# A change to a kernel

A Trainium2 kernel in Tile. Each change is traced through the code before it is run; then its result is given, and at the end why.

## The inputs

From the reference program:

~~~python
D_MODEL = 1024
BATCH = 1
SEQ = 1024
DEPTH = 1
DEC_BATCH = 8
DEC_SEQ = 16
PAST_LEN = 256
CHUNK = 64
EPS = 1e-6
MLA_HEADS = 16
QK_NOPE = 64
QK_ROPE = 32
V_HEAD = 64
Q_LORA = 384
KV_LORA = 256
ROPE_THETA = 10000.0
MLA_SCALE = (QK_NOPE + QK_ROPE) ** -0.5
Q_BLOCK = 128
GM_CHUNK = 128
GM_GROUPS = 8
GM_WIDTH = 1024
GM_GROUP_DIM = GM_WIDTH // GM_GROUPS
N_MEM = 256
MEM_HEADS = 4
MEM_HEAD_DIM = 128
MEM_SCALE = MEM_HEAD_DIM ** -0.5
PEER_HEADS = 8
N_KEYS = 128
N_EXPERTS = N_KEYS * N_KEYS
PEER_TOPK = 16
PEER_QDIM = 256
PEER_HALF = PEER_QDIM // 2
PEER_BLOCK = 128
IN_TOTAL = Q_LORA + KV_LORA + QK_ROPE + 2 * GM_WIDTH + 2 * D_MODEL
kernel_name = 'hybrid_mla_gmlp_peer_stream_step'
~~~

The reference program's inputs, by name, type and shape:

~~~text
x_prompt: float32 [1, 1024, 1024]
x_sample: float32 [8, 16, 1024]
cache_mla_ckv: float32 [1, 8, 256, 256]
cache_mla_krope: float32 [1, 8, 256, 32]
cache_mem_k: float32 [1, 8, 256, 4, 128]
cache_mem_v: float32 [1, 8, 256, 4, 128]
mem_prompt: float32 [1, 256, 1024]
g_mix: float32 [1, 1024]
w_in: float32 [1, 1024, 4768]
g_q_lat: float32 [1, 384]
w_uq: float32 [1, 384, 1536]
g_qn: float32 [1, 64]
g_qr: float32 [1, 32]
g_kv_lat: float32 [1, 256]
g_kr: float32 [1, 32]
w_uk: float32 [1, 256, 1024]
w_uv: float32 [1, 256, 1024]
g_kn: float32 [1, 64]
w_oa: float32 [1, 1024, 1024]
g_gm: float32 [1, 1024]
w_s: float32 [1, 8, 128, 128]
b_s: float32 [1, 8, 128]
w_ob: float32 [1, 1024, 1024]
w_o: float32 [1, 1024, 1024]
g_xattn: float32 [1, 1024]
g_mem: float32 [1, 1024]
w_cq: float32 [1, 1024, 512]
g_cq: float32 [1, 128]
w_ck: float32 [1, 1024, 512]
g_ck: float32 [1, 128]
w_cv: float32 [1, 1024, 512]
w_co: float32 [1, 512, 1024]
g_ffn: float32 [1, 1024]
w_pq: float32 [1, 1024, 2048]
sub_keys: float32 [1, 8, 2, 128, 128]
peer_u: float32 [1, 16384, 1024]
peer_v: float32 [1, 16384, 1024]
~~~

## The kernel

This version passes the check below. Parts that the changes do not touch are left out, as marked.

~~~python
from contextlib import ExitStack
import numpy as np
import concourse.bass as bass
import concourse.bacc as bacc
import concourse.tile as tile
from concourse import mybir
from concourse.bass_utils import run_bass_kernel_spmd
F32 = mybir.dt.float32
F32R = mybir.dt.float32r
BF = mybir.dt.bfloat16
I32 = mybir.dt.int32
U32 = mybir.dt.uint32
AF = mybir.ActivationFunctionType
ALU = mybir.AluOpType
AX = mybir.AxisListType
PSUM = bass.MemoryType.PSUM
DRAM = bass.MemoryType.DRAM
P = 128
D = 1024
SEQ = 1024
NST, STOK, PAST = 8, 16, 256
NTILE = 9
SAMPLE = 8
H = 16
QLAT, KVLAT, ROPE, NOPE, QKD, VH = 384, 256, 32, 64, 96, 64
MH, MD, NMEM = 4, 128, 256
EPS = 1e-6
MLA_SCALE = float(96 ** -0.5)
MEM_SCALE = float(128 ** -0.5)
NEG = -1e30
PAIRS = [(a, 16 // (a + 1)) for a in range(16)]
NCAND = sum(n for _, n in PAIRS)
DENSE = (3, 4, 5, 6)
SUPER = 4
GROUPS = [(0,), (1, 2), (3, 4, 5), (6, 7, 8)]
TMAX = 3 * P
DIAG = 24 + 8 * 32
LAG = 5
A4 = 10
PLAG = (0, 2, 3)
GATHER = 1456.0
ROUTE = 4000.0
DEFER = 6000.0
RPACE = True
NORM = True
POV = 'tr'
TAIL = 7000.0
SCATTER = 4000.0
HURRY = 1.0
BANDWIDTH = 360.0
ET = mybir.EngineType
MANUAL = ()
PACE = True
NOSYNC = mybir.DependencyInfo(mybir.DependencyClass.NoSync, mybir.DependencyReason.DATA)
def pack(w, ncol):
    k, n = w.shape
    return np.ascontiguousarray(w.reshape(k // P, P, n // ncol, ncol).transpose(2, 1, 0, 3))
def cols(v):
    return v.reshape(-1, P).T
def rope_tables():
    inv = (np.float32(10000.0) ** (-np.arange(16, dtype=np.float32) / np.float32(16))).astype(np.float32)
    pos = np.concatenate([np.arange(SEQ), np.tile(PAST + np.arange(STOK), NST)]).astype(np.float32)
    ang = (pos[:, None] * inv[None, :]).astype(np.float32).reshape(NTILE, P, 16).transpose(1, 0, 2)
    c, s = np.cos(ang).astype(np.float32), np.sin(ang).astype(np.float32)
    return np.concatenate([c, c], -1), np.concatenate([-s, s], -1)
def layout(i):
    f = {k: np.asarray(v)[0] if k not in ('x_prompt', 'x_sample', 'mem_prompt') else np.asarray(v)
         for k, v in i.items()}
    a = {}
    a['x'] = np.concatenate([f['x_prompt'].reshape(SEQ, D), f['x_sample'].reshape(P, D)], 0)
    a['mem'] = f['mem_prompt'].reshape(NMEM, D)
    past = f['cache_mla_ckv']
    a['past'] = np.concatenate([past.transpose(0, 2, 1).reshape(NST, 2, P, PAST).transpose(0, 2, 1, 3),
                                past.reshape(NST, 2, P, KVLAT).transpose(0, 2, 1, 3)], 2)
    a['kropeT'] = f['cache_mla_krope'].transpose(0, 2, 1)
    a['cmk'] = f['cache_mem_k'].transpose(2, 3, 0, 1)
    a['cmv'] = f['cache_mem_v'].reshape(NST, 2, P, MH, MD).transpose(3, 2, 0, 1, 4).reshape(MH, P, 16, MD)
    w = f['w_in']
    o = np.cumsum([0, QLAT, KVLAT + ROPE, D, D, D, D])
    a['w_cq_lat'] = w[:, o[0]:o[1]].reshape(2, 4, P, QLAT).transpose(0, 2, 1, 3)
    a['w_ckv'] = w[:, o[1]:o[2]].reshape(2, 4, P, KVLAT + ROPE).transpose(0, 2, 1, 3)
    a['w_zu'] = pack(w[:, o[2]:o[3]], 256)
    a['w_zv'] = pack(w[:, o[3]:o[4]], 256)
    a['w_ga'] = pack(w[:, o[4]:o[5]], 256)
    a['w_gb'] = pack(w[:, o[5]:o[6]], 256)
    uq = f['w_uq'].reshape(QLAT, H, QKD)
    a['w_uq'] = pack(np.concatenate([uq[:, :, :NOPE].reshape(QLAT, -1), uq[:, :, NOPE:].reshape(QLAT, -1)], 1), 512)
    a['w_uk'] = pack(f['w_uk'], 1024)
    a['w_ukT'] = f['w_uk'].reshape(KVLAT, 2, 8 * NOPE).transpose(1, 2, 0).reshape(2, 8, NOPE, KVLAT).transpose(0, 2, 1, 3)
    a['w_uv'] = pack(f['w_uv'], 1024)
    for n in ('w_oa', 'w_ob', 'w_o', 'w_pq', 'w_cq', 'w_ck', 'w_cv'):
        a[n] = pack(f[n], 256)
    a['w_co'] = pack(f['w_co'], 512)
    a['skT'] = f['sub_keys'].transpose(3, 0, 1, 2).reshape(P, 16, P)
    a['wsT'] = f['w_s'].transpose(2, 0, 1)
    a['bs'] = f['b_s'].reshape(1, 8, P)
    a['bs_s'] = np.tile(f['b_s'][:, None, :STOK], (1, NST, 1)).reshape(1, 8, P)
    a['gcol'] = np.concatenate([cols(f[n]) for n in ('g_mix', 'g_xattn', 'g_ffn', 'g_gm', 'g_mem', 'g_q_lat', 'g_cq')], 1)
    a['gqk'] = np.stack([f['g_qn'], f['g_kn']], 1)
    gq, gk = f['g_qr'], f['g_kr']
    sw = lambda v: np.concatenate([v[16:], v[:16]])
    a['grow'] = np.concatenate([gq, sw(gq), gk, sw(gk), f['g_kv_lat'], f['g_ck'], f['g_ffn'], f['g_gm']])[None]
    rc, rs = rope_tables()
    a['rope'] = np.stack([rc, rs], 1)
    ident = np.eye(P, dtype=np.float32)
    blk = np.where(np.arange(P)[:, None] // STOK == np.arange(P)[None] // STOK, 0.0, NEG).astype(np.float32)
    tril = (np.arange(P)[:, None] <= np.arange(P)[None]).astype(np.float32)
    iota = np.tile(np.arange(P, dtype=np.float32)[None], (P, 1))
    a['const'] = np.concatenate([ident, blk, tril, iota], 1)
    a['peer_u'], a['peer_v'] = f['peer_u'], f['peer_v']
    a['uT'] = f['peer_u'].reshape(P, P, 8, P).transpose(0, 3, 2, 1)
    return {k: np.ascontiguousarray(v) for k, v in a.items()}
OUTS = {'y': (SEQ + P, D), 'ckv': (SEQ + P, KVLAT), 'kr': (SEQ + P, ROPE), 'mk': (NMEM, MH * MD),
        'mv': (NMEM, MH * MD), 'vg': (P, D)}
def bc(ap, shape):
    return ap.to_broadcast(shape)
class Net:
    def __init__(self, ctx, tc, A, groups=GROUPS, peer=True, debug=None):
        self.tc, self.nc, self.A = tc, tc.nc, A
        self.groups, self.peer, self.debug = groups, peer, debug
        self.cp = self.pool(ctx, "const", 1)
        self.rt = self.pool(ctx, "experts", 4)
        self.gp = self.pool(ctx, "gather", LAG + 1)
        self.ps = self.pool(ctx, "psum", 2, space=PSUM)
        self.dr = self.pool(ctx, "dram", 1, space=DRAM)
        self.clock = self.gclock = self.rclock = self.tclock = 0.0
        self.busy, self.last = False, None
        self.routes, self.tails, self.ready, self.late = [], [], [], []
        self.stream = self.gathers()
        self.open = self.spread = 0
        self.hurry = 1.0
        self.sclock, self.scatters = 0.0, self.scatter()
    def pool(self, ctx, name, bufs, **k):
        return ctx.enter_context(self.tc.tile_pool(name=name, bufs=bufs, **k))
    def mm(self, out, lhsT, rhs, share=1, **k):
        n = 1
        for d in rhs.shape[1:]:
            n *= d
        self.clock += max(n, 128) * (0.43 if rhs.dtype == F32R else 1.69) / share
        i = self.nc.tensor.matmul(out, lhsT, rhs, **k)
        if self.busy:
            self.after(i)
        else:
            self.last = i
            self.pump()
    def after(self, i):
        if self.last is not None and PACE:
            self.tc.add_manual_dep(i.ins, self.last.ins.name, NOSYNC, reason="pace")
    def tr(self, out, in_):
        self.clock += 110
        i = self.nc.tensor.transpose(out, in_, self.ident)
        if self.busy:
            self.after(i)
    def pump(self):
        if self.busy:
            return
        self.busy = True
        while self.routes and self.rclock <= self.clock:
            self.step_route()
        while self.tails and self.tclock <= self.clock:
            self.step_tail()
        while self.sclock <= self.clock:
            t = next(self.scatters, None)
            if t is None:
                self.sclock = self.clock
                break
            self.sclock += t
        while self.gclock <= self.clock:
            t = next(self.stream)
            if t is None:
                self.gclock = self.clock
                break
            self.gclock += t
        self.busy = False
    def step_route(self):
        t = next(self.routes[0])
        if t is None:
            if not self.tails:
                self.tclock = self.rclock
            self.tails.append(self.routes.pop(0))
        else:
            self.rclock += t
    def step_tail(self):
        try:
            self.tclock += next(self.tails[0]) * self.hurry
        except StopIteration:
            self.tails.pop(0)
    def force_route(self):
        self.busy = True
        if self.routes:
            self.step_route()
            self.clock = max(self.clock, self.rclock)
        else:
            self.step_tail()
            self.clock = max(self.clock, self.tclock)
        self.busy = False
        self.pump()
    def finish_routes(self):
        while self.routes or self.tails:
            self.force_route()
    def finish_scatter(self):
        while self.spread < len(self.dense):
            self.busy = True
            t = next(self.scatters, None)
            self.busy = False
            if t is None and (self.routes or self.tails):
                self.force_route()
            elif t is not None:
                self.clock += t
                self.sclock = self.clock
                self.pump()
    def drain(self):
        self.busy = True
        while next(self.stream) is not None:
            pass
        self.busy = False
    def dma(self, out, in_):
        n = 4
        for d in out.shape:
            n *= d
        self.gclock += n / BANDWIDTH
        return self.nc.sync.dma_start(out, in_)
    store = dma
    def mid(self, name, n=1024):
        return self.a4.tile([P, 1024], F32, name=name, tag="a4")[:, :n]
    def spare(self, name):
        return self.sm.tile([P, 3 * TMAX], F32, name=name, tag="cqT", bufs=1)
    def small(self, name, n, tag, bufs):
        return self.sm.tile([P, n], F32, name=name, tag=tag, bufs=bufs)
    def psum(self, tag, name):
        if tag == "y":
            return self.ps.tile([P, 1024], F32, name=name, tag="y", bufs=1)
        return self.ps.tile([P, 512], F32, name=name, tag=tag, bufs=2)
    def weight(self, key, c):
        src = self.A[key][c]
        k, n = src.shape[1:]
        w = self.wp.tile([P, 2048], F32, name="w", tag="w")
        v = w[:, :k * n].rearrange("p (k n) -> p k n", k=k)
        self.dma(v, src)
        return v
    def rows(self, key, off, n):
        ap = self.A[key]
        return bass.AP(tensor=ap.tensor, offset=ap.offset + off, ap=[[0, P], [1, n]])
    def act_slot(self, name, T, k=8):
        t = self.act.tile([P, 8 * TMAX], F32, name=name, tag="act")
        return t[:, :k * T].rearrange("p (k t) -> p k t", k=k)
    def copy(self, out, in_, **k):
        self.nc.scalar.activation(out, in_, AF.Copy, **k)
    def rstd(self, ss, m):
        nc = self.nc
        r = self.small("rs", 48, "rstd", 6)[:, :m]
        nc.scalar.activation(r, ss, AF.Sqrt, bias=self.eps)
        nc.vector.reciprocal(r, r)
        return r
    def mmN(self, out, xT, i, w, k0=0, start=True, stop=True):
        K = w.shape[1]
        for k in range(K):
            self.mm(out, xT[:, k0 + k, i * P:(i + 1) * P], w[:, k, :],
                    start=start and k == 0, stop=stop and k == K - 1)
    def mmT(self, out, xT, w, nb):
        K = w.shape[1]
        for k in range(K):
            self.mm(out, w[:, k, nb * P:(nb + 1) * P], xT[:, k, :], start=k == 0, stop=k == K - 1)
    def transposes(self, src, parts, dst, scale=None):
        for c in range(0, len(src), 4):
            m = min(4, len(src) - c)
            pt = self.psum("tr", "pt")
            for k in range(m):
                self.tr(pt[:parts, k * P:k * P + P], src[c + k])
            o, s = dst[:, c:c + m, :], pt[:parts, :m * P].rearrange("p (k t) -> p k t", k=m)
            self.copy(o, s) if scale is None else self.copy(o, s, scale=scale)
    def flip(self, x, n):
        xt = x[:, :n * P].rearrange("p (k t) -> p k t", k=n)
        self.transposes([xt[:, k, :] for k in range(n)], P, xt)
        return xt
    def squares(self, ss, x):
        junk = self.mid("junk")
        self.nc.scalar.activation(junk, x, AF.Square, scale=1.0 / 32, accum_out=ss)
    def normT(self, xs, ss, gain, dst, spill=None):
        nc, n = self.nc, len(xs)
        r = self.rstd(ss[:, :n], n)
        for i, x in enumerate(xs):
# ... lines 283 to 286 left out
            for c in range(2):
                pt = self.psum("tr", "pt")
                for k in range(4):
                    self.tr(pt[:, k * P:k * P + P], xn[:, (4 * c + k) * P:(4 * c + k + 1) * P])
                nc.vector.tensor_tensor(dst[:, 4 * c:4 * c + 4, i * P:(i + 1) * P],
                                        pt.rearrange("p (k t) -> p k t", k=4),
                                        bc(gain[:, 4 * c:4 * c + 4, None], [P, 4, P]), op=ALU.mult)
    def head_squares(self, ss, src, heads, d):
        sq = self.mid("sq", heads * d).rearrange("p (h d) -> p h d", h=heads)
        self.nc.scalar.activation(sq, src, AF.Square, scale=float(d) ** -0.5)
        self.nc.vector.reduce_sum(ss, sq, axis=AX.X)
    def rotate(self, out, xn, t, which, heads):
        nc = self.nc
        cg, sg = self.rope[:, which, t, :], self.rope[:, which + 1, t, :]
        tmp = self.small("rtmp", 256, "rtmp", 1)[:, :heads * ROPE].rearrange("p (h r) -> p h r", h=heads)
        nc.vector.tensor_tensor(tmp[:, :, :16], xn[:, :, 16:], bc(sg[:, None, :16], [P, heads, 16]), op=ALU.mult)
        nc.vector.tensor_tensor(tmp[:, :, 16:], xn[:, :, :16], bc(sg[:, None, 16:], [P, heads, 16]), op=ALU.mult)
        nc.vector.tensor_tensor(out, xn, bc(cg[:, None, :], [P, heads, ROPE]), op=ALU.mult)
        nc.vector.tensor_tensor(out, out, tmp, op=ALU.add)
    def setup(self):
        nc, A, cp = self.nc, self.A, self.cp
        const = cp.tile([P, A['const'].shape[1]], F32, name="const")
        self.dma(const, A['const'])
        self.ident, self.blk = const[:, :P], const[:, P:2 * P]
        self.tril, self.iota = const[:, 2 * P:3 * P], const[:, 3 * P:]
        self.eps = cp.tile([P, 1], F32, name="eps")
        nc.vector.memset(self.eps, EPS)
        gcol = cp.tile([P, 44], F32, name="gcol")
# ... lines 315 to 318 left out
        grow = cp.tile([P, 512], F32, name="grow")
        self.dma(grow, self.rows('grow', 0, 512))
        self.g_kv, self.g_ck = grow[:, 128:384], grow[:, 384:512]
        gqk = cp.tile([P, 2], F32, name="gqk")
        self.dma(gqk[:NOPE], A['gqk'])
        self.one = cp.tile([P, 1], F32, name="one")
        nc.vector.memset(self.one, 1.0)
        self.gq = cp.tile([P, 1], F32, name="gq")
# ... lines 327 to 331 left out
        self.diag = cp.tile([P, 4, DIAG], F32, name="diag")
        nc.gpsimd.memset(self.diag, 0.0)
        dt = lambda name, shape: self.dr.tile(shape, F32, name=name)
# ... lines 335 to 340 left out
        self.ed = {t: self.dr.tile([P, 2, P], I32, name=f"ed{t}") for t in range(NTILE)}
        self.x2d = {t: dt(f"x2d{t}", [P, D]) for t in range(NTILE)}
        self.h3d = {t: dt(f"h3d{t}", [P, D]) for t in range(NTILE)}
    def rope_tables(self, tiles):
        n = len(tiles)
        raw = self.mid("rope", 2 * n * ROPE).rearrange("p (a t r) -> p a t r", a=2, t=n)
        self.dma(raw, self.A['rope'][:, :, tiles[0]:tiles[0] + n])
        self.rope = self.small("rope", 4 * 3 * ROPE, "rope", 1)[:, :4 * n * ROPE].rearrange("p (a t r) -> p a t r", a=4, t=n)
        for k in range(4):
            self.nc.vector.tensor_tensor(self.rope[:, k], raw[:, k % 2],
                                         bc(self.g_rope[:, None, 32 * k:32 * k + 32], [P, n, ROPE]), op=ALU.mult)
# ... lines 352 to 375 left out
    def heads_out(self, xas, dst, scale=None):
        for c, xa in enumerate(xas):
            xt = self.mid("xt").rearrange("p (h t) -> p h t", h=8)
            self.transposes([xa[:, h, :] for h in range(8)], QKD, xt[:QKD], scale=scale)
            self.store(dst[:, 8 * c:8 * c + 8], xt[:QKD])
    def key_squares(self, ss, ckT, wk):
        for c in range(2):
            pk = self.psum("mm", "pk")
            for k in range(2):
                self.mm(pk, ckT[:, k, :], wk[:, k, c * 512:(c + 1) * 512], start=k == 0, stop=k == 1)
            self.head_squares(ss[:, 8 * c:8 * c + 8], pk.rearrange("p (h d) -> p h d", h=8), 8, NOPE)
# ... lines 387 to 436 left out
    def inputs(self, tiles):
        ss = self.small("ssx", 4, "ss8", 4)
        xs = []
        for i, t in enumerate(tiles):
            x = self.mid("x")
            self.dma(x, self.A['x'][t * P:(t + 1) * P])
            self.squares(ss[:, i:i + 1], x)
            xs.append(x)
        return xs, ss
    def head(self, tiles, xs, ss):
        hT = self.act_slot("hT", P * len(tiles))
        self.normT(xs, ss, self.gc['mix'], hT)
        return hT
    def latents(self, tiles, hT):
        nc, n = self.nc, len(tiles)
        ss = self.small("ssl", 12, "ssl", 2)
        lat = [self.mid("lat", QLAT + KVLAT + ROPE) for _ in tiles]
# ... lines 454 to 465 left out
    def projections(self, tiles, hT, lat, r):
        nc, A = self.nc, self.A
        n, T = len(tiles), P * len(tiles)
        vgs = self.act_slot("vg", T)
        vg = [vgs.rearrange("p k t -> p (k t)")[:, i * D:(i + 1) * D] for i in range(n)]
        def zv(c):
            w = self.weight('w_zv', c)
            for i in range(n):
                pz = self.psum("mm", "pz")
                self.mmN(pz[:, :256], hT, i, w)
                nc.scalar.activation(vg[i][:, c * 256:(c + 1) * 256], pz[:, :256], AF.Gelu)
# ... lines 477 to 481 left out
        for i, t in enumerate(tiles):
            l = lat[i]
            cq, ck, kr = l[:, :384], l[:, 384:640], l[:, 640:672]
            nc.vector.tensor_scalar(cq, cq, r[:, 3 * i:3 * i + 1], None, op0=ALU.mult)
            pt = self.psum("tr", "pt")
            for k in range(3):
                self.tr(pt[:, k * P:(k + 1) * P], cq[:, k * P:(k + 1) * P])
            nc.vector.tensor_tensor(cqT[:, :, i * P:(i + 1) * P], pt[:, :384].rearrange("p (k t) -> p k t", k=3),
                                    bc(self.gc['q_lat'][:, :, None], [P, 3, P]), op=ALU.mult)
# ... lines 491 to 528 left out
        for i, t in enumerate(tiles):
            if t == SAMPLE:
# ... lines 531 to 534 left out
                self.store(self.own_t, co)
                pt = self.psum("tr", "pt")
                self.tr(pt[:ROPE, :P], krs[:, i, :])
                kt = self.small("krT", 256, "sk", 2)[:ROPE, :P]
                self.copy(kt, pt[:ROPE, :P])
# ... lines 540 to 555 left out
        for c in range(4):
            w = self.weight('w_zu', c)
            for b in range(2):
                pz = self.psum("mm", "pz")
                self.mmT(pz[:, :T], hT, w, b)
                nc.scalar.activation(uT[:, 2 * c + b, :], pz[:, :T], AF.Gelu)
        m = len([t for t in tiles if t != SAMPLE])
        if SAMPLE in tiles:
            i = tiles.index(SAMPLE)
# ... lines 565 to 597 left out
        for c in range(4):
            wg, wo = self.weight('w_gb', c), self.weight('w_ob', c)
            for b in range(2):
                pg, po = self.psum("mm", "pg"), self.psum("mm", "po")
                self.mmT(pg[:, :T], hT, wg, b)
                sg = self.small("sg", TMAX, "row", 2)[:, :T]
                nc.scalar.activation(sg, pg[:, :T], AF.Sigmoid)
                self.mmT(po[:, :T], uT, wo, b)
                nc.vector.tensor_tensor(bT[:, 2 * c + b, :], po[:, :T], sg, op=ALU.mult)
        sa = self.act_slot("sa", T)
        for c in range(4):
            w = self.weight('w_ga', c)
            for b in range(2):
                pg = self.psum("mm", "pg")
                self.mmT(pg[:, :T], hT, w, b)
                nc.scalar.activation(sa[:, 2 * c + b, :], pg[:, :T], AF.Sigmoid)
        return bT, sa
    def softmax(self, chunks, name, pr=None):
        nc = self.nc
        m = self.small("smx", 8, "smx", 8)
        k = len(chunks)
        if pr is None:
            pr = self.mid(name)
# ... lines 621 to 637 left out
    def pipeline(self, units, stages, lags):
        for s in range(len(units) + max(lags)):
            for f, l in zip(stages, lags):
                if 0 <= s - l < len(units):
                    f(units[s - l])
    def attend_prompt(self, tiles, oT, filler):
        nc = self.nc
        ts = [t for t in tiles if t != SAMPLE]
        if not ts:
            return
        n, nk = len(ts), ts[-1] + 1
        st, ld = {}, {}
        def load(hp):
            hs = slice(2 * hp, 2 * hp + 2)
            qt = self.mid("qts").rearrange("p (h t k) -> p h t k", h=2, t=4)
            self.dma(qt[:QKD, :, :n], self.qd[:, hs, ts[0]:nk])
            kt = []
            for h in range(2):
                k = self.mid("kts").rearrange("p (t k) -> p t k", t=8)
                self.dma(k[:QKD, :nk], self.kd[:, 2 * hp + h, :nk])
                kt.append(k)
            vt = self.mid("vts").rearrange("p (t v) -> p t v", t=8)
            self.dma(vt[:, :nk], self.vd[:, :nk, hp * P:(hp + 1) * P])
            ld[hp] = qt, kt, vt
# ... lines 662 to 677 left out
        def flip(u):
            st[u] = self.flip(st[u], ts[u[1]] + 1)
        def values(u):
            hp, i, h = u
            if not h:
                return
            vt, t = ld[hp][2], ts[i]
            po = self.psum(POV, "pov")
            for k in range(t + 1):
                for e in range(2):
                    self.mm(po[64 * e:64 * e + 64, :P], vt[:, k, 64 * e:64 * e + 64], st[hp, i, e][:, k, :], 2,
                            start=k == 0, stop=k == t, tile_position=(0, 64 * e))
            self.copy(oT[:, hp, i * P:(i + 1) * P], po[:, :P])
        def fill(u):
            if u[1:] == (0, 0):
                next(filler, None)
                next(filler, None)
        units = [(hp, i, h) for hp in range(H // 2) for i in range(n) for h in range(2)]
        self.pipeline(units, (fill, scores, flip, values), (0,) + PLAG)
    def masked_q(self, qT, parts):
        s = qT.rearrange("p (g two t) -> p two g t", two=2, t=STOK)
        d = self.qm[:parts].rearrange("p b (g two t) -> p b two g t", two=2, t=STOK)
        for b in range(2):
            self.nc.vector.tensor_copy(d[:, b, b], s[:, b])
    def stream_scores(self, s, k, parts):
        for b in range(2):
            for g in range(4):
                self.mm(s[32 * g:32 * g + 32, :], self.qm[:parts, b, 32 * g:32 * g + 32], k(2 * g + b), 4,
                        start=b == 0, stop=b == 1, tile_position=(0, 32 * g))
    def attend_sample(self, tiles, oT):
        nc, A, rp = self.nc, self.A, self.rpast
        i = tiles.index(SAMPLE)
        oc = self.wp.tile([P, 2048], F32, name="oc", tag="w")[:STOK].rearrange("p (b d) -> p b d", b=NST)
# ... lines 711 to 718 left out
        for half in range(2):
            hs = slice(8 * half, 8 * half + 8)
            wk = self.wp.tile([P, 2048], F32, name="wkT", tag="w").rearrange("p (h d) -> p h d", h=8)
# ... lines 722 to 760 left out
            def scores(b):
                pa, kr, u, tm = st[b]
                s = self.psum("s", "s")[:, :PAST + STOK]
                self.mm(s, qr[:, b].rearrange("p h t -> p (h t)"), kr, start=True, stop=False)
                for c in range(2):
                    self.mm(s[:, c * P:(c + 1) * P], tm[:, c], self.ident, start=False, stop=False)
                self.mm(s[:, PAST:], tm[:STOK, 2], self.ident[:STOK, :STOK], start=False, stop=True)
                self.softmax([s], "pr", u[:, 3 * P:])
            def flip(b):
                pa, kr, u, tm = st[b]
                pr = u[:, 3 * P:]
                pt = self.psum("tr", "pt")
                for c in range(3):
                    w = min(P, PAST + STOK - c * P)
                    self.tr(pt[:w, c * P:c * P + P], pr[:, c * P:c * P + w])
                self.copy(u[:, :2 * P], pt[:, :2 * P])
                self.copy(u[:STOK, 2 * P:3 * P], pt[:STOK, 2 * P:3 * P])
            def values(b):
                pa, kr, u, tm = st[b]
                po = self.psum("mm", "pol")
                for m in range(2):
                    for c in range(3):
                        l, r = (pa[:, 2 + c], tm[:, c]) if c < 2 else (oc[:, b], tm[:STOK, c])
                        self.mm(po[:, m * P:(m + 1) * P], l[:, m * P:(m + 1) * P], r, start=c == 0, stop=c == 2)
                    self.copy(ol[m][:, :, b, :], po[:, m * P:(m + 1) * P].rearrange("p (h t) -> p h t", h=8))
            self.pipeline(list(range(NST)), (values, flip, scores, keys), (3, 2, 1, 0))
            for hp in range(4):
                po = self.psum("tr", "pov")
                for e in range(2):
                    h = 2 * hp + e
# ... lines 791 to 796 left out
    def merge(self, tiles, oT, bT, sa, after):
        nc, A = self.nc, self.A
        n, T = len(tiles), P * len(tiles)
        ahead = self.inputs(after) if after else None
        for c in range(4):
# ... lines 802 to 822 left out
    def residual(self, x, po, c, w, ss):
        xc = x[:, c * w:(c + 1) * w]
        self.nc.vector.tensor_tensor(xc, po[:, :w], xc, op=ALU.add)
        junk = self.sm.tile([P, 512], BF, name="junk", tag="junk", bufs=1)[:, :w]
        self.nc.scalar.activation(junk, xc, AF.Square, scale=1.0 / 32, accum_out=ss)
    def total(self, part, n):
        ss = self.small("ssx", 4, "ss8", 4)
        self.nc.vector.reduce_sum(ss[:, :n], part[:, :n], axis=AX.X)
        return ss
    def cross(self, tiles, xs, ss):
        nc, A = self.nc, self.A
        n, T = len(tiles), P * len(tiles)
        h2T = self.act_slot("h2T", T)
        self.normT(xs, ss, self.gc['xattn'], h2T)
# ... lines 837 to 847 left out
        def load(h):
            k = self.act.tile([P, 8 * TMAX], F32, name="cks", tag="act")[:, :2048].rearrange("p (b k) -> p b k", b=NST)
            self.dma(k, A['cmk'][h])
            v = self.wp.tile([P, 2048], F32, name="cvs", tag="w").rearrange("p (b c v) -> p b c v", b=NST, c=2)
            self.dma(v, A['cmv'][h].rearrange("p (b c) v -> p b c v", b=NST))
            ld[h] = k, v
# ... lines 854 to 865 left out
        def query(i):
            qT = self.mid("xqT", 512).rearrange("p (h t) -> p h t", h=MH)
            self.transposes([qn[i][:, h, :] for h in range(MH)], P, qT, scale=self.gc['cq'])
            qn[i] = qT
# ... lines 870 to 885 left out
        def flip(u):
# ... lines 887 to 891 left out
            nc.vector.memset(st[u], 0.0)
            pt = self.psum("tr", "pt")
            for c in range(2):
                self.tr(pt[:, c * P:(c + 1) * P], pr[:, c * P:(c + 1) * P])
            s5 = pt[:, :256].rearrange("p (c g two t) -> p c two g t", c=2, two=2, t=STOK)
            d5 = st[u].rearrange("p c b (g two t) -> p c b two g t", two=2, t=STOK)
# ... lines 898 to 927 left out
    def top16(self, v, ix, s, w):
        nc = self.nc
        s2 = self.rp.tile([P, P], F32, name="s2", tag="s2", bufs=4)[:, :w]
        i = nc.vector.max(v[:, :8], s)
        if RPACE:
            self.after(i)
        nc.vector.max_index(ix[:, :8], v[:, :8], s)
        nc.vector.match_replace(s2, v[:, :8], s, -3.0e38)
        nc.vector.max(v[:, 8:], s2)
        nc.vector.max_index(ix[:, 8:], v[:, 8:], s2)
    def pre_route(self, tiles, xs, ss):
        nc, A = self.nc, self.A
        T = P * len(tiles)
# ... lines 941 to 943 left out
        def spill(i, xn):
            self.store(self.x2d[tiles[i]], xs[i])
            if self.debug:
                self.store(A['x2'][tiles[i] * P:(tiles[i] + 1) * P], xs[i])
            hh = self.mid("h3")
            nc.vector.tensor_tensor(hh, xn, gf, op=ALU.mult)
            self.store(self.h3d[tiles[i]], hh)
        self.normT(xs, ss, self.gc['ffn'], h3T, spill)
        return h3T
    def route(self, tiles, h3T):
        nc, A = self.nc, self.A
        n, T = len(tiles), P * len(tiles)
        sv = [self.rp.tile([P, 16, 16], F32, name="sv", tag="sv", bufs=3) for _ in tiles]
        si = [self.rp.tile([P, 16, 16], U32, name="si", tag="si", bufs=3) for _ in tiles]
# ... lines 958 to 977 left out
        for i, t in enumerate(tiles):
            sif = self.rp.tile([P, 16, 16], F32, name="sif", tag="sif", bufs=1)
            nc.vector.tensor_copy(sif, si[i])
            cand = self.rp.tile([P, 8, NCAND], F32, name="cand", tag="cand", bufs=1)
            cidx = self.rp.tile([P, 8, NCAND], F32, name="cidx", tag="cidx", bufs=1)
# ... lines 983 to 993 left out
            tv = self.rp.tile([P, 8, 16], F32, name="tv", tag="tv", bufs=1)
            ti = self.rp.tile([P, 8, 16], U32, name="ti", tag="ti", bufs=1)
# ... lines 996 to 999 left out
            tif = self.rp.tile([P, 8, 16], F32, name="tif", tag="tif", bufs=1)
            nc.vector.tensor_copy(tif, ti)
            ef = self.rp.tile([P, 8, 16], F32, name="ef", tag="ef", bufs=1)
            yield TAIL
            for h in range(8):
                oh = self.rp.tile([P, 16, NCAND], F32, name="oh", tag="oh", bufs=1)
# ... lines 1006 to 1012 left out
            eu = self.rp.tile([P, P], I32, name="eu", tag="eu", bufs=1)
            nc.vector.tensor_copy(eu, ef.rearrange("p h k -> p (h k)"))
            ij = []
            if t in self.dense:
                for op, c in ((ALU.logical_shift_right, 7), (ALU.bitwise_and, P - 1)):
                    e = self.rp.tile([P, P], I32, name="eij", tag="ev", bufs=1)
                    nc.vector.tensor_scalar(e, eu, c, None, op0=op)
                    ef2 = self.rp.tile([P, P], F32, name="efij", tag="efij", bufs=1)
                    nc.vector.tensor_copy(ef2, e)
                    yield DEFER
                    pt = self.psum("s", "pt")
                    self.tr(pt[:, :P], ef2)
                    self.pick_out(pt, t, len(ij))
                    ij.append(e)
            else:
                yield DEFER
                pt = self.psum("s", "pt")
                self.tr(pt[:, :P], ef.rearrange("p h k -> p (h k)"))
                ev = self.rp.tile([P, P], I32, name="ev", tag="ev", bufs=1)
                nc.vector.tensor_copy(ev, pt[:, :P])
            g = self.rp.tile([P, 8, 16], F32, name="g", tag="g", bufs=1)
            nc.vector.tensor_tensor(g, tv, bc(tv[:, :, 0:1], [P, 8, 16]), op=ALU.subtract)
            nc.scalar.activation(g, g, AF.Exp)
            sg = self.rp.tile([P, 8], F32, name="sgm", tag="sgm", bufs=1)
            nc.vector.reduce_sum(sg, g, axis=AX.X)
            nc.vector.reciprocal(sg, sg)
            nc.vector.tensor_tensor(g, g, bc(sg[:, :, None], [P, 8, 16]), op=ALU.mult)
            if t in self.dense:
                yield DEFER
                pt = self.psum("s", "pt")
                self.tr(pt[:, :P], g.rearrange("p h k -> p (h k)"))
                self.pick_out(pt, t, 2)
                self.picks.append(t)
            elif self.peer:
                self.store(self.ed[t][:, 0], eu)
                self.store(self.ed[t][:, 1], ev)
                self.store(self.pd[t][:, 2], g.rearrange("p h k -> p (h k)"))
                self.ready.append(t)
            yield 0.0
    def pick_out(self, pt, t, k):
        et = self.rp.tile([P, P], F32, name="ijT", tag="ijT", bufs=1)
        self.copy(et, pt[:, :P])
        self.store(self.pd[t][:, k], et)
    def gather(self, src, idx, name):
        q = self.gp.tile([P, D], F32, name=name, tag="g")
        i = self.nc.gpsimd.indirect_dma_start(out=q, out_offset=None, in_=src,
                                          in_offset=bass.IndirectOffsetOnAxis(ap=idx, axis=0))
        self.after(i)
        return q
    def inner(self, t):
        nc = self.nc
        hx = self.rt.tile([P, D], F32, name="hx", tag="hx", bufs=1)
        self.dma(hx, self.h3d[t])
        e = self.rt.tile([P, 2, P], I32, name="e", tag="e", bufs=2)
        self.dma(e, self.ed[t])
        g = self.rt.tile([P, P], F32, name="gg", tag="gg", bufs=1)
        self.dma(g, self.pd[t][:, 2])
        eu, ev = e[:, 0], e[:, 1]
        dots = self.rt.tile([P, P], F32, name="dots", tag="dots", bufs=2)
        def dot(k, u):
            self.after(nc.vector.tensor_tensor_reduce(u, u, hx, 1.0, 0.0, ALU.mult, ALU.add, accum_out=dots[:, k:k + 1]))
        for k in range(P):
            self.late.append((dot, k, self.gather(self.A['peer_u'], eu[:, k:k + 1], "u")))
            yield
        self.done = t, ev, g, dots
    def weights(self, t, ev, g, dots):
        w = self.rt.tile([P, P], F32, name="wk", tag="wk", bufs=1)
        self.nc.scalar.activation(w, dots, AF.Gelu)
        self.nc.vector.tensor_tensor(w, w, g, op=ALU.mult)
        py = self.psum("y", "py")
        self.tr(py[:, :P], w)
        wt = self.rt.tile([P, P], F32, name="wt", tag="wt", bufs=1)
        self.copy(wt, py[:, :P])
        self.outs.append((t, ev, wt.rearrange("p (q r) -> p q r", q=4), py))
    def outer(self, t, ev, wt, py):
        nc = self.nc
        def place(part):
            dv = self.diag[:, :, 24:].rearrange("p q (r s) -> p q r s", s=32)[:, :, :, 0]
            nc.vector.tensor_copy(dv, wt[:, :, 8 * part:8 * part + 8])
        def add(part, r, q, v):
            o = 24 + 32 * r - (r + 8 * part)
            for c in range(2):
                self.mm(py[32 * q:32 * q + 32, c * 512:(c + 1) * 512], self.diag[:, q, o:o + 32],
                        v[:, c * 512:(c + 1) * 512], 3, start=part + r == 0, stop=part + r == 10,
                        tile_position=(0, 32 * q))
        def finish(x2):
            nc.vector.tensor_tensor(x2, py, x2, op=ALU.add)
            self.store(self.A['y'][t * P:(t + 1) * P], x2)
        for part in range(4):
            self.late.append((place, part))
            for r in range(8):
                for q in range(4):
                    tok = 32 * q + 8 * part + r
                    self.late.append((add, part, r, q, self.gather(self.A['peer_v'], ev[:, tok:tok + 1], "v")))
                    yield
        x2 = self.gp.tile([P, D], F32, name="x2", tag="g")
        self.dma(x2, self.x2d[t])
        self.late.append((finish, x2))
        yield
    def gathers(self):
        self.outs, self.done = [], None
        u = v = None
        while True:
            m = 0
            if self.done and v is None and not self.outs:
                self.late.append((self.weights, *self.done))
                self.done = None
            if u is None and self.ready and not self.done:
                u = self.inner(self.ready.pop(0))
            if u is not None:
                try:
                    next(u)
                    m += 1
                except StopIteration:
                    u = None
                self.settle()
            if v is None and self.outs:
                v = self.outer(*self.outs.pop(0))
            if v is not None:
                try:
                    next(v)
                    m += 1
                except StopIteration:
                    v = None
                self.settle()
            if m:
                yield m * GATHER
            elif u is None and v is None and not self.ready and not self.outs and not self.done:
                if self.late:
                    self.settle(0)
                else:
                    yield None
    def settle(self, lag=None):
        while len(self.late) > (LAG if lag is None else lag):
            f, *a = self.late.pop(0)
            f(*a)
    def scatter(self):
        nc, sp = self.nc, self.rp
        self.gd = {t: self.dr.tile([P, P, P], F32, name=f"gd{t}") for t in self.dense}
        for t in self.dense:
            while t not in self.picks:
                yield None
            pk = sp.tile([P, 3, P], F32, name="pk", tag="pk", bufs=1)
            self.dma(pk, self.pd[t])
            iT, jT, gT = (pk[:, e, :] for e in range(3))
            def build(t0):
                a = sp.tile([P, 4, P], F32, name="sa", tag="sa", bufs=2)
                b = sp.tile([P, 4, P], F32, name="sb", tag="sb", bufs=2)
                for e in range(4):
                    c = slice(t0 + e, t0 + e + 1)
                    nc.vector.tensor_scalar(a[:, e], self.iota, iT[:, c], gT[:, c], op0=ALU.is_equal, op1=ALU.mult)
                    nc.scalar.activation(b[:, e], self.iota, AF.Abs, bias=jT[:, c], scale=-1.0)
                nc.scalar.activation(b, b, AF.Relu, bias=self.one, scale=-1.0)
                return a, b
            ab = build(0)
            yield SCATTER
            for t0 in range(0, P, 4):
                a, b = ab
                if t0 + 4 < P:
                    ab = build(t0 + 4)
                pg = self.psum("s", "pgs")
                for e in range(4):
                    self.mm(pg[:, e * P:(e + 1) * P], a[:, e], b[:, e], start=True, stop=True)
                st = sp.tile([P, 4, P], F32, name="stage", tag="stage", bufs=2)
                self.copy(st, pg.rearrange("p (e j) -> p e j", e=4))
                self.store(self.gd[t][t0:t0 + 4].rearrange("t i j -> i t j"), st)
                yield SCATTER * self.hurry
            self.spread += 1
    def split(self, hi, lo, raw):
        self.copy(hi, raw)
        self.nc.vector.tensor_tensor(lo, raw, hi.bitcast(F32), op=ALU.subtract)
    def dense_layer(self, ctx):
        nc, A = self.nc, self.A
        tiles = self.dense
        n = len(tiles)
        T = n * P
        dp = self.pool(ctx, "dense", 2)
        hh = dp.tile([P, 8, T], F32R, name="hh", bufs=1)
        hl = dp.tile([P, 8, T], F32R, name="hl", bufs=1)
        ys = []
        for i, t in enumerate(tiles):
            x = dp.tile([P, D], F32, name="dx", tag="u", bufs=3)
            self.dma(x, self.h3d[t])
            for c in range(2):
                pt = self.psum("mm", "pt")
                for k in range(4):
                    self.tr(pt[:, k * P:k * P + P], x[:, (4 * c + k) * P:(4 * c + k + 1) * P])
                p3 = pt.rearrange("p (k t) -> p k t", k=4)
                a, b = hh[:, 4 * c:4 * c + 4, i * P:(i + 1) * P], hl[:, 4 * c:4 * c + 4, i * P:(i + 1) * P]
                self.copy(a, p3)
                nc.vector.tensor_tensor(b, p3, a.bitcast(F32), op=ALU.subtract)
            y = dp.tile([P, D], F32, name=f"dy{i}", bufs=1)
            self.dma(y, self.x2d[t])
            ys.append(y)
        held = {}
        def inner(s):
            ph = dp.tile([P, SUPER, T], F32R, name="ph", tag="ph", bufs=2)
            pl = dp.tile([P, SUPER, T], F32R, name="pl", tag="pl", bufs=2)
            for e in range(SUPER):
                blk = s * SUPER + e
                if e % 4 == 0:
                    gs = [dp.tile([P, 4, P], F32, name="dg", tag="dg", bufs=2 * n) for _ in tiles]
                    for i, t in enumerate(tiles):
                        self.dma(gs[i], self.gd[t][:, blk:blk + 4])
                u = dp.tile([P, 8, P], F32, name="u", tag="u", bufs=3)
                self.dma(u, A['uT'][blk])
                uh = dp.tile([P, 8, P], F32R, name="uh", tag="uh", bufs=2)
                ul = dp.tile([P, 8, P], F32R, name="ul", tag="ul", bufs=2)
                self.split(uh, ul, u)
                ps = self.psum("mm", "pu")
                for d in range(8):
                    self.mm(ps[:, :T], uh[:, d, :], hh[:, d, :], start=d == 0, stop=False)
                    self.mm(ps[:, :T], uh[:, d, :], hl[:, d, :], start=False, stop=False)
                for d in range(8):
                    self.mm(ps[:, :T], ul[:, d, :], hh[:, d, :], start=False, stop=d == 7)
                pg = self.psum("tr" if n < 4 else "mm", "pgt")
                for i in range(n):
                    self.tr(pg[:, i * P:(i + 1) * P], gs[i][:, e % 4])
                a = dp.tile([P, T], F32, name="da", tag="da", bufs=2)
                nc.scalar.activation(a, ps[:, :T], AF.Gelu)
                nc.vector.tensor_tensor(a, a, pg[:, :T], op=ALU.mult)
                self.copy(ph[:, e, :], a)
                nc.vector.tensor_tensor(pl[:, e, :], a, ph[:, e, :].bitcast(F32), op=ALU.subtract)
            held[s] = ph, pl
        def outer(s):
            ph, pl = held.pop(s)
            for half in range(2):
                po = [self.psum("s" if i < 2 else "tr", f"pd{i}") for i in range(n)]
                for e in range(SUPER):
                    blk = s * SUPER + e
                    v = dp.tile([P, 512], F32, name="v", tag="v", bufs=4)
                    self.dma(v, A['peer_v'][blk * P:(blk + 1) * P, half * 512:(half + 1) * 512])
                    vh = dp.tile([P, 512], F32R, name="vh", tag="vh", bufs=3)
                    vl = dp.tile([P, 512], F32R, name="vl", tag="vl", bufs=2)
                    self.split(vh, vl, v)
                    for i in range(n):
                        c = slice(i * P, (i + 1) * P)
                        self.mm(po[i], ph[:, e, c], vh, start=e == 0, stop=False)
                        self.mm(po[i], ph[:, e, c], vl, start=False, stop=False)
                        self.mm(po[i], pl[:, e, c], vh, start=False, stop=e == SUPER - 1)
                for i in range(n):
                    y = ys[i][:, half * 512:(half + 1) * 512]
                    nc.vector.tensor_tensor(y, po[i], y, op=ALU.add)
        inner(0)
        for s in range(P // SUPER):
            if s + 1 < P // SUPER:
                inner(s + 1)
            outer(s)
        for i, t in enumerate(tiles):
            self.store(A['y'][t * P:(t + 1) * P], ys[i])
    def mixer(self, ctx):
        self.act = self.pool(ctx, "act", 3)
        self.wp = self.pool(ctx, "w", 3)
        self.a4 = self.pool(ctx, "a4", A4)
        self.sm = self.pool(ctx, "small", 2)
        self.setup()
        groups = [list(g) for g in self.groups]
        hT = self.head(groups[0], *self.inputs(groups[0]))
        lat = self.latents(groups[0], hT)
        for gi, tiles in enumerate(groups):
            after = groups[gi + 1] if gi + 1 < len(groups) else None
            T = P * len(tiles)
            bT, sa = self.projections(tiles, hT, *lat)
            self.finish_routes()
            if gi == 0:
                self.memory()
            oT = self.act_slot("oT", T)
            norms = iter(self.past_norms()) if SAMPLE in tiles else iter(())
            self.attend_prompt(tiles, oT, norms)
            for _ in norms:
                pass
            if SAMPLE in tiles:
                self.attend_sample(tiles, oT)
            xs, ss, hT = self.merge(tiles, oT, bT, sa, after)
            ss = self.cross(tiles, xs, ss)
            if after:
                lat = self.latents(after, hT)
            h3T = self.pre_route(tiles, xs, ss)
            self.rclock = self.clock
            parts = [tiles]
            if not after:
                self.hurry = HURRY
                parts = [[t for t in tiles if t in self.dense], [t for t in tiles if t not in self.dense]]
            for p in filter(None, parts):
                i = tiles.index(p[0])
                self.routes.append(self.route(p, h3T[:, :, i * P:(i + len(p)) * P]))
                self.open += 1
        while self.open:
            self.force_route()
    def run(self):
        self.dense = DENSE if self.peer else ()
        self.picks = []
        with self.tc.manual_schedule(engines=set(MANUAL)) if MANUAL else ExitStack():
            many = len(self.dense) > 3
            with ExitStack() as whole:
                self.rp = self.pool(whole, "route", 4) if many else self.rt
                with ExitStack() as part:
                    self.mixer(part)
                self.finish_scatter()
                if many:
                    self.finish_routes()
            if self.dense:
                with ExitStack() as part:
                    self.dense_layer(part)
            self.drain()
def build(nc, tc, A, **k):
    with ExitStack() as ctx:
        Net(ctx, tc, A, **k).run()
def kernel(**inputs):
    a = layout(inputs)
    nc = bacc.Bacc("TRN2", target_bir_lowering=False, num_devices=1)
    A = {n: nc.dram_tensor(n, v.shape, F32, kind="ExternalInput").ap() for n, v in a.items()}
    for n, s in OUTS.items():
        A[n] = nc.dram_tensor(n, s, F32, kind="ExternalOutput").ap()
    with tile.TileContext(nc) as tc:
        build(nc, tc, A)
    r = run_bass_kernel_spmd(nc, [a], core_ids=[0])
    o = r.results[0]
    y, ckv, kr = o['y'], o['ckv'], o['kr']
    return (y[:SEQ].reshape(1, SEQ, D), y[SEQ:].reshape(NST, STOK, D),
            ckv[:SEQ].reshape(1, 1, SEQ, KVLAT), kr[:SEQ].reshape(1, 1, SEQ, ROPE),
            o['mk'].reshape(1, 1, NMEM, MH, MD), o['mv'].reshape(1, 1, NMEM, MH, MD),
            ckv[SEQ:].reshape(1, NST, STOK, KVLAT), kr[SEQ:].reshape(1, NST, STOK, ROPE),
            o['vg'].reshape(1, NST, STOK, D))
~~~

## The check

Each version is built for the chip and then run in the instruction-level simulator with its race detector on. The run must end, and the outputs must be finite and agree with the reference within bounds. A version can fail by a data race, a semaphore race, a deadlock, NaN or inf, wrong values, a read of memory that it has not written, or a refusal by the build. The simulator fills memory that was never written with NaN and refuses most reads of bytes that still belong to an earlier tile. Tile gives a tile its slot at its first write; tiles of one tag take their slots in the order in which the code first writes them, while other ready work may be reordered; a deadlock over slots is found when the kernel is built.

## Change 1, to the kernel above

~~~diff
--- before.py
+++ after.py
@@ -30,18 +30,20 @@
 NEG = -1e30
 PAIRS = [(a, 16 // (a + 1)) for a in range(16)]
 NCAND = sum(n for _, n in PAIRS)
-DENSE = (3, 4, 5, 6)
+DENSE = (4, 5, 6)
 SUPER = 4
 GROUPS = [(0,), (1, 2), (3, 4, 5), (6, 7, 8)]
 TMAX = 3 * P
 DIAG = 24 + 8 * 32
-LAG = 5
+LAG = 6
 A4 = 10
 PLAG = (0, 2, 3)
-GATHER = 1456.0
+GATHER = 1400.0
 ROUTE = 4000.0
 DEFER = 6000.0
 RPACE = True
+MANY = False
+GB = 4
 NORM = True
 POV = 'tr'
 TAIL = 7000.0
@@ -1210,10 +1212,10 @@
             pl = dp.tile([P, SUPER, T], F32R, name="pl", tag="pl", bufs=2)
             for e in range(SUPER):
                 blk = s * SUPER + e
-                if e % 4 == 0:
-                    gs = [dp.tile([P, 4, P], F32, name="dg", tag="dg", bufs=2 * n) for _ in tiles]
+                if e % GB == 0:
+                    gs = [dp.tile([P, GB, P], F32, name="dg", tag="dg", bufs=2 * n) for _ in tiles]
                     for i, t in enumerate(tiles):
-                        self.dma(gs[i], self.gd[t][:, blk:blk + 4])
+                        self.dma(gs[i], self.gd[t][:, blk:blk + GB])
                 u = dp.tile([P, 8, P], F32, name="u", tag="u", bufs=3)
                 self.dma(u, A['uT'][blk])
                 uh = dp.tile([P, 8, P], F32R, name="uh", tag="uh", bufs=2)
@@ -1227,7 +1229,7 @@
                     self.mm(ps[:, :T], ul[:, d, :], hh[:, d, :], start=False, stop=d == 7)
                 pg = self.psum("tr" if n < 4 else "mm", "pgt")
                 for i in range(n):
-                    self.tr(pg[:, i * P:(i + 1) * P], gs[i][:, e % 4])
+                    self.tr(pg[:, i * P:(i + 1) * P], gs[i][:, e % GB])
                 a = dp.tile([P, T], F32, name="da", tag="da", bufs=2)
                 nc.scalar.activation(a, ps[:, :T], AF.Gelu)
                 nc.vector.tensor_tensor(a, a, pg[:, :T], op=ALU.mult)
@@ -1303,7 +1305,7 @@
         self.dense = DENSE if self.peer else ()
         self.picks = []
         with self.tc.manual_schedule(engines=set(MANUAL)) if MANUAL else ExitStack():
-            many = len(self.dense) > 3
+            many = MANY
             with ExitStack() as whole:
                 self.rp = self.pool(whole, "route", 4) if many else self.rt
                 with ExitStack() as part:
~~~

### Trace

1. The diff, hunk by hunk.
 - `DENSE = (4, 5, 6)`: tile 3 leaves the dense path. This touches `gd`, `picks`, `ready`, and n and T in `dense_layer`.
 - `LAG = 6`: pool "gather" gets 7 slots of tag "g", and the late queue gets 6 entries.
 - `GATHER = 1400.0`: pacing only.
 - `MANY = False`, `GB = 4`: new names.
 - The `dg` load and its transpose use `GB`, equal to the old literal 4.
 - `many = MANY`: `self.rp` becomes `self.rt`, and `finish_routes()` before the dense layer is skipped.

2. Does every tile still get its y rows, each from one writer? In `route`, `if t in self.dense` is tested per tile. Tile 3 now takes the `else` arm: it writes `ev` from `pt`, stores `ed[3][:, 0]`, `ed[3][:, 1]` and `pd[3][:, 2]`, then runs `self.ready.append(3)`. `ed`, `x2d` and `h3d` cover `range(NTILE)`. The line creating `pd` is left out. Tiles 4, 5, 6 are stored by the dense loop and 0, 1, 2, 3, 7, 8 by `finish`, so there are nine tiles with no overlap.

3. Does the scatter end? `gd` is built for 4, 5, 6. `while t not in self.picks: yield None` waits for tails. In `finish_scatter`, None with tails present calls `force_route`, so tile 6 is reached. `spread` reaches 3, which is `len(self.dense)`. The last group's parts are [6] and [7, 8], the same split as before, so `sv` and `si` need at most three slots. Group (3, 4, 5) also needs three.

4. With `finish_routes()` skipped, can tiles 7 and 8 be lost? After `finish_scatter` their tail may be unfinished, and `drain` only advances the stream. Tails then advance in `pump`, called by each non-busy `mm` of the dense layer. One inner block has 24 matmuls of 384 × 0.43 = 165, about 3960. One outer block has 18 of 512 × 0.43 = 220, again about 3960. Over 128 blocks the clock gains about 1,000,000. The tail of two tiles yields TAIL 7000 and DEFER 6000 a handful of times, with other yields in left-out lines. Even at ten yields of 7000 per tile this is 140,000. `while self.tails and self.tclock <= self.clock` therefore empties the list early in the dense layer. `ready` gets 7 and 8, and `drain` runs until the stream yields None. No rows are lost.

5. Does a late tail touch a closed pool? The printed tail code uses `self.rp`, which is now `rt` and stays open for the whole build, plus PSUM and DRAM. The mixer pools close at the same place in both versions. `while self.open` steps the route before that; the decrement is left out. The earlier version also ran tails after the mixer closed, in `finish_scatter` and `finish_routes`, so the same tail instructions ran after those pools closed.

6. Do tags collide in the merged pool? `rt` holds hx, e, gg, dots, wk, wt. `rp` holds s2, sv, si, sif, cand, cidx, tv, ti, tif, ef, oh, eu, ev, efij, g, sgm, ijT, pk, sa, sb, stage. The tag "g" of the gathers is in `gp`, another pool. No printed name is shared.

7. PSUM tag "s" has two slots. In the dense layer `po[0]` and `po[1]` use "s", and a tail's `pt` also wants "s". Can that lock? Case one: the pump after the first `mm(po[0])` runs a tail. First writes are po0, pt, po1. pt takes slot 2, is read by `pick_out` or the `ev` copy, and frees it for po1. Its inputs come from route tiles, none from po. Case two: the pump comes after po1 is written. pt waits for po0, whose remaining matmuls need ph, pl, vh and vl, none of which need pt. `after` makes the transpose follow `self.last`, but gives a non-busy `mm` no edge from the transpose, so the remaining matmuls into po0 can go first. The add into y then frees po0. The wait has no cycle, in a middle trip as in the first.

8. Tag "tr": `"tr" if n < 4 else "mm"` sends pg to "tr", with po[2] also "tr". Per super-step there are four pg, then po[2] twice. Each pg is freed by the multiply into `a`, each po[2] by the add. Neither needs a later "tr" tile. Banks: mm 2, tr 2, s 2, y 2 (a 4 KiB tile), total 8. T = 384 fp32 is 1536 bytes, inside one bank. Each matmul group opens with start, and within one bank the three transposes only overwrite, so cleared bits do no harm (the Trainium skill's PSUM page says transposes packed in a bank are fine since nothing accumulates).

9. LAG 6 against 7 slots. After a settle six entries remain. The next gather makes seven tiles, then `settle` emits the oldest reader before the eighth gather is written. `x2` is also one over six. `place` and `weights` hold no "g" tile. At a change of tile in `inner`, the new `hx` (bufs=1) is written in code before six old dots. Those dots need old u, old hx and `dots`, and through `after` the matmul `self.last`, none of which needs the new `hx`, so they can pass the waiting load. New gathers need `e`, with two slots. The new `gg` waits for the old `weights`, which reads nothing of the new tile except through FIFO order of `late`. `weights` needs "y", and the preceding `finish` is ahead of it in `late`. It closes.

10. `dg` indexing: `e % GB` over e 0..3 loads `blk:blk + 4` once per super-step. The last block is 124:128, inside 128. bufs = 6 with three tiles gives two generations. `inner(s+1)` needs gs of s+1 while gs of s is already consumed by transposes.

11. Space in the dense phase, bytes per partition. hh, hl, u, dy, ph, pl, dg: 7 × 12288 = 86016. uh, ul 16384; da 3072; v 8192; vh 6144; vl 4096. Sum 123904. Gather pool: 7 × 4096 = 28672. Expert tiles: 4096 + 2048 + 512 + 1024 + 512 + 512 = 8704. Route and scatter tiles, with NCAND = 50: s2 2048, sv and si 6144, sif 1024, cand and cidx 3200, tv, ti, tif, ef 2048, oh 3200, eu, ev, efij, g 2048, sgm 32, ijT 512, pk 1536, sa, sb, stage 12288, sum 34080. Printed constants are about 9500. The total is about 204860 against about 208 KiB, leaving about 8000. Left-out lines of `route` and `setup` could add tiles, so the total cannot be made exact. The printed part fits.

12. Space in the mixer grows only by one gather slot, 4096. Printed: 9500 + 42784 + 28672 + act 36864 + w 24576 + a4 40960 = 183356, plus printed small tiles of roughly 16000, about 200000. Left-out tiles of `small` are unknown, so this stays an open risk without a finding.

13. Scatter DRAM order: `gd[t]` is stored by tiles t0 and read by `dg` loads through tracked DRAM tiles, with `finish_scatter` ahead in code. `pk` is loaded after `picks.append`, itself after the third `pick_out` store. Tile 3 is read from `ed` only after `ready.append`. Every read has a writer first.

14. Weighing: no printed line gives a race, a slot cycle, a lost row or a wrong index. The riskiest new access is the tail's "s" transpose among the dense accumulations. It is closed, for `po[i]` already written, by `mm` taking the `else` arm with no edge from it, and by the add that frees `po[i]`. What remains is a build refusal for space, through unseen tiles. The forecast is that the version passes.

Verdict before the run: it passes the check (chance of passing: 80 in 100).

### Result

The version passed the check.

## Why change 1 passed

A near version was refused by the build:

~~~text
ValueError: Not enough space for pool "dense" with 146 kb per partition, max_allocated=0 in MemoryType.SB. There was 133.375 kb per partition left
  Pool allocated at kernel.py:136
  line 1330, in kernel: build(nc, tc, A)
  line 1321, in build: with ExitStack() as ctx:
~~~

From that version to this one:

~~~diff
--- before.py
+++ after.py
@@ -31,13 +31,13 @@
 PAIRS = [(a, 16 // (a + 1)) for a in range(16)]
 NCAND = sum(n for _, n in PAIRS)
-DENSE = (3, 4, 5, 6)
+DENSE = (4, 5, 6)
 SUPER = 4
 GROUPS = [(0,), (1, 2), (3, 4, 5), (6, 7, 8)]
 TMAX = 3 * P
 DIAG = 24 + 8 * 32
-LAG = 5
+LAG = 6
 A4 = 10
 PLAG = (0, 2, 3)
-GATHER = 1456.0
+GATHER = 1400.0
 ROUTE = 4000.0
 DEFER = 6000.0
~~~

The riskiest place is SBUF space at `dp = self.pool(ctx, "dense", 2)`. With `many = MANY` and `MANY = False`, `self.rp` is `self.rt`, so the routing and scatter tiles stay allocated beside the dense pool.

The near version kept four dense tiles there, so T = 512. Its dense tags sum to 149504 bytes: hh and hl 32768, tag u 12288, the dy tiles 16384, ph and pl 32768, dg 16384, uh and ul 16384, da 4096, v 8192, vh 6144, vl 4096. That is exactly the 146 kb of the message, against 133.375 kb left.

`DENSE = (4, 5, 6)` makes T = 384 and the same sum 123904 bytes, 121 KiB. `LAG = 6` adds one 4096-byte gather slot, so about 129.375 KiB should remain, a margin of about 8.4 KiB (derived, not printed by a run). Left at four tiles, the pool could not fit with either LAG.

In the kernel before the change, four tiles fitted because `many = len(self.dense) > 3` put the routing tiles in a "route" pool that closes before `dense_layer`. The deciding rule, that open pools must fit together in a partition, comes from the message; the sizes come from the code.

On a chip. No chip run of this version is shown, and a pass in the simulator leaves that open.

The trace in hindsight. The forecast was right. Step 11 decided it. Its dense sum of 123904 recounts correctly, and its tiles outside the dense pool, less the added gather slot, come to 76860 bytes against about 76300 implied by the message and the limit of about 208 KiB. Steps 11 and 12 leaned on a rough constant total and on unseen tiles of `route`, `setup` and the small pool; the result settles that both phases fit. Step 4 guessed the number of tail yields, and the pass shows that tiles 7 and 8 reach y. The slot doubts of steps 7 to 9 are settled for the build. The trace did not say that four tiles under `many = MANY` would fail, which is what the near version shows.

To carry over. When a change keeps a pool open across a later phase, add that phase's pool in bytes with the tile count that sets its shapes and `bufs`, and include every other pool the same change enlarges.
